# A change to a kernel

A Trainium2 kernel in raw Bass. Each change is traced through the code before it is run; then its result is given, and at the end why.

## The inputs

From the reference program:

~~~python
D_MODEL = 1024
BATCH = 1
SEQ = 512
DEPTH = 1
N_HEADS = 8
HEAD_DIM = 64
ATTN_WIDTH = N_HEADS * HEAD_DIM
KV_RANK = 128
IDX_HEADS = 8
IDX_DIM = 64
TOPK_MAX = 256
Q_BLOCK = 128
CHUNK = 128
GMLP_GROUPS = 4
GMLP_GROUP_DIM = 128
GMLP_WIDTH = GMLP_GROUPS * GMLP_GROUP_DIM
NUM_BUCKETS = 32
MAX_DISTANCE = 128
N_GROUPS = 4
EXPERTS_PER_GROUP = 8
N_EXPERTS = N_GROUPS * EXPERTS_PER_GROUP
TOP_K_INNER = 2
D_FF_EXPERT = 256
EPS = 1e-6
IN_SIZES = (ATTN_WIDTH, KV_RANK, IDX_HEADS * IDX_DIM, IDX_DIM, IDX_HEADS, GMLP_WIDTH, GMLP_WIDTH, D_MODEL, D_MODEL)
IN_COLS = ATTN_WIDTH + KV_RANK + IDX_HEADS * IDX_DIM + IDX_DIM + IDX_HEADS + 2 * GMLP_WIDTH + 2 * D_MODEL
DEPTH_2 = 2
N_HEADS_2 = 16
ATTN_WIDTH_2 = N_HEADS_2 * HEAD_DIM
DILATED_PATTERNS = ((128, 1), (512, 4), (2048, 16))
N_GROUPS_2 = len(DILATED_PATTERNS)
FOX_Q_BLOCK = 128
ROT_DIM = HEAD_DIM // 4
ROPE_THETA = 500000.0
D_FF = -(-8 * D_MODEL // (3 * 256)) * 256
RMS_EPS = 1e-6
NEG_INF = -1e30
def setup_inputs(seed=0):
    out = dict(first_inputs(seed))
    for name, value in second_inputs(seed + 1).items():
        if name != "x":
            out[name + "_2"] = value
    return out
def setup_inputs(seed=0):
    import zlib
    import numpy as np
    out = dict(_drawn_inputs(seed))
    spreads = {}
    factors = {'kv_norm_g': 4.367,
     'ln_v_g': 8.0,
     'ln_v_b': 5.228,
     'b_spatial': 8.0,
     'norm1_g': 3.17,
     'router_expert_b': 2.69,
     'final_norm_g': 4.301,
     'a_norm_2': 8.0,
     'b_norm_2': 6.675,
     'final_norm_2': 7.146,
     'ffn_norm_2': 5.805}
    for name, (base, spread) in spreads.items():
        noise = np.random.default_rng([zlib.crc32(name.encode()), seed]).standard_normal(out[name].shape)
        drawn = base * np.exp(spread * noise) if base else spread * noise
        out[name] = __import__('jax').numpy.asarray(drawn.astype(out[name].dtype))
    for name, factor in factors.items():
        out[name] = (out[name] * factor).astype(out[name].dtype)
    return out
~~~

## The kernel

This version passes the check below. Parts that the changes do not touch are left out, as marked.

~~~python
import concourse.bass as bass
from concourse import mybir
from contextlib import ExitStack
F32 = mybir.dt.float32
F32R = mybir.dt.float32r
I32 = mybir.dt.int32
ALU = mybir.AluOpType
ACT = mybir.ActivationFunctionType
AXX = mybir.AxisListType.X
P = 128
T = 512
NT = T // P
# ... lines 13 to 33 left out
C_IDENT = 0
# ... lines 35 to 45 left out
C_COLS = C_SIN + 128
# ... lines 47 to 60 left out
def two_blocks_kernel(nc, a):
# ... lines 62 to 65 left out
    cst = at("cst", 17, [P, C_COLS])
# ... lines 67 to 148 left out
    both = at("both", AR + 26.75, [P, NT, NE])
# ... lines 150 to 215 left out
    bank = [ctx.enter_context(nc.psum_tensor(f"bank{i}", [P, 512], F32)) for i in range(8)]
    G = bank[0:4]
    TB = bank[4:6]
    SB = bank[6:8]
    S3 = [bank[6], bank[7], bank[2]]
    T3 = [bank[4], bank[5], bank[3]]
    ident = cst[:, C_IDENT:C_IDENT + P]
    ones = cst[:, C_ONES:C_ONES + P]
# ... lines 224 to 238 left out
    dve_step = sem("dve_step")
# ... lines 240 to 243 left out
    nm_rows = sem("nm_rows")
# ... lines 245 to 274 left out
    at_max = sem("at_max")
# ... lines 276 to 353 left out
    ff_down_free = sem("ff_down_free")
# ... lines 355 to 410 left out
    def _(sp):
# ... lines 412 to 429 left out
        sp.dma_start(cst[:, :], a["table"]).then_inc(cst_loaded, 16)
# ... lines 431 to 440 left out
        sp.wait_ge(nm_rows, NT)
# ... lines 442 to 502 left out
        sp.wait_ge(nm_rows, 2 * NT)
# ... lines 504 to 562 left out
              .then_inc(tile_loaded[t], 16)
        for i in range(2):
            load_wide(B_AOUT + 2 + i, a["a_w_out_2"][0], 4 * i, 512)
        def ffn_loads(l):
            w_gu, w_dn = by_k(a["ffn_w_gu_2"][l]), a["ffn_w_down_2"][l]
            for r, chunks in enumerate(FF_ROUNDS):
                n0 = B_FFN[l] + FF_BLOCK[r]
                with sp.Fori(0, chunks // 2) as i:
                    for c in range(2):
                        slot = (n0 + c) % 2
                        dst = shaped(raw, slot, 8)
                        col = P * (FF_CHUNK[r] + c) + 2 * P * i
                        load(n0 + c + 2 * i, slot, [(dst[:, :, 0:P], w_gu[:, :, bass.ds(col, P)]),
                                                    (dst[:, :, P:2 * P], w_gu[:, :, bass.ds(col + FF, P)])])
                for half in range(2):
                    for i in range(2):
                        n = n0 + chunks + 2 * half + i
                        k0, kn = FF_CHUNK[r] + 4 * i, min(4, chunks - 4 * i)
                        dst = shaped(raw, n % 2, 4)
                        src = by_k(w_dn)
                        load(n, n % 2, [(dst[:, k:k + kn // 2, :],
                                         src[:, k0 + k:k0 + k + kn // 2, 512 * half:512 * half + 512])
                                        for k in (0, kn // 2)])
        ffn_loads(0)
        w_b = a["b_w_in_2"][0]
        def fox_load(r, kind):
            load_tall(B_FOX + 3 * r + kind, w_b, kind * D + 256 * r)
        def decay_rows(r):
            sp.dma_start(ncb[r % 2][:, :, :], d_c[QUAD * r:QUAD * r + QUAD, :].partition_broadcast(P))\
              .then_inc(fo_ncb[r % 2], 16)
        fox_load(0, 0)
        fox_load(0, 1)
        sp.wait_ge(phase_done, 3 * 11)
        sp.dma_start(fw_raw[:, :, :], by_k(w_b)[:, :, 3 * D:3 * D + 16]).then_inc(fo_loaded, 16)
        sp.dma_start(fb[:, :], a["b_f_2"][0].partition_broadcast(P)).then_inc(fo_loaded, 16)
        fox_load(0, 2)
        fox_load(1, 0)
        sp.wait_ge(fo_row, 1)
        sp.dma_start(d_c, cT[:, :]).then_inc(fo_row_stored, 16)
        sp.wait_ge(fo_row_stored, 16)
        decay_rows(0)
        decay_rows(1)
        for r in range(1, 4):
            if r > 1:
                fox_load(r, 0)
                sp.wait_ge(at_max, 96 + 16 * (r - 1))
                decay_rows(r)
            fox_load(r, 1)
            fox_load(r, 2)
        for kh in range(2):
            for half in range(2):
                load_wide(B_BOUT + 2 * kh + half, a["b_w_out_2"][0], 4 * kh, 512 * half)
        ffn_loads(1)
        sp.dma_start(gw2[:, :], a["final_norm_2"].partition_broadcast(P)).then_inc(gw2_loaded, 16)
        for t in range(NT):
            sp.wait_ge(nm_rows, 7 * NT + t + 1)
            sp.dma_start(a["out"][0, t * P:(t + 1) * P, :], xn[:, t, :]).then_inc(out_stored, 16)
        sp.wait_ge(out_stored, 16 * NT)
    @block.tensor
    def _(pe):
        def phase_mark():
            pe.drain().then_inc(phase_done, 1)
        def phase_end(k):
            phase_mark()
            pe.wait_ge(phase_done, 3 * k)
        def pass3(out, sta, mov, start, stop):
            pe.matmul(out, sta[0], mov[0], start=start, stop=False)
            pe.matmul(out, sta[0], mov[1], start=False, stop=False)
            return pe.matmul(out, sta[1], mov[0], start=False, stop=stop)
        def narrow(out, sta, split, n, k):
            def high_part():
                return pe.matmul(out, sta[0], split[:, k, :], start=(k == 0), stop=(k == KD - 1))
            def low_part():
                return pe.matmul(out[:, 0:n], sta[1], split[:, k, 0:n], start=False, stop=False)
            if k == 0:
                high_part()
                return low_part()
            low_part()
            return high_part()
        def weights(slot, k):
# ... lines 643 to 648 stand in the diff
            chunk[0] += 1
            if m >= 2:
                pe.wait_ge(turn_free, m - 1)
            for t, src in enumerate(tiles):
                last = pe.transpose(TB[m % 2][:, t * P:(t + 1) * P], src, ident)
            last.then_inc(turned, 1)
        def turn_norm(r, product):
            pe.wait_ge(nm_rows, NT * (r + 1))
            first = chunk[0]
            for c in range(KD + 2):
                if c >= 2:
                    pe.wait_ge(turn_free, first + c - 1)
                    product(c - 2)
                if c < KD:
                    turn([xn[:, t, c * P:(c + 1) * P] for t in range(NT)])
        def by_rows(n, mov_k, act, k0, kn, outs, free, done, start, stop, order=0):
            block_ready(n)
            wh, wl = weights(n % 2, mov_k)
            for t in range(NT):
                if start and free is not None:
                    free(t)
                for k in range(kn):
                    sta = (tokens(act[0], k0 + k, t, order), tokens(act[1], k0 + k, t, order))
                    last = pass3(outs[t][:, :], sta, (wh[:, k, :], wl[:, k, :]), start and k == 0, stop and k == kn - 1)
                if stop:
                    last.then_inc(done, 1)
            if not stop:
                last.then_inc(block_used, 1)
        pe.wait_ge(cst_loaded, 16)
        pe.wait_ge(ws_loaded, 16)
        turn([ws_raw[:, g, :] for g in range(4)])
        hh = (h_high, h_low)
        def in_free(j):
            if 4 <= j < 8:
                pe.wait_ge(misc_copied, j - 3)
            elif j >= 8:
                pe.wait_ge(in_evac, j - 7)
        def tall(n, j0, before=None):
            block_ready(n)
            wh, wl = weights(n % 2, 8)
            for m in range(2):
                if before:
                    before(m)
                in_free(j0 + m)
                for k in range(KD):
                    c = slice(m * P, (m + 1) * P)
                    last = pass3(G[(j0 + m) % 4][:, :], (wh[:, k, c], wl[:, k, c]),
                                 (h_high[:, k, :], h_low[:, k, :]), k == 0, k == KD - 1)
                if m == 0:
                    last.then_inc(in_out, 1)
            return last
        wh, wl = weights(0, 8)
        def misc_product(k):
            if k == 0:
                block_ready(B_MISC)
            for t in range(NT):
                last = pass3(G[t][:, 0:200], (tokens(h_high, k, t, 0), tokens(h_low, k, t, 0)),
                             (wh[:, k, 0:200], wl[:, k, 0:200]), k == 0, k == KD - 1)
                if k == KD - 1:
                    last.then_inc(in_out, 1)
        turn_norm(0, misc_product)
        def bias_row(h):
            if h:
                pe.wait_ge(band_copied, 2 * h)
            pe.matmul(SB[0][:, 0:T], relb_wide[:, h, :], onehot[:, 0:T], start=True, stop=True)
            pe.matmul(SB[1][:, 0:P], relb_wide[:, h, :], onehot[:, T:BAND], start=True, stop=True)\
              .then_inc(band_psum, 1)
        pe.wait_ge(band_vec_loaded, 32)
        pe.wait_ge(relb_wide_done, 1)
        for i in range(2):
            tall(B_Q + i, 4 + 2 * i, lambda m: bias_row(2 * i + m)).then_inc(in_out, 1)
        pe.wait_ge(ck_root, 1)
        turn([misc[:, t, 0:P] for t in range(NT)])
        turn([misc[:, t, P:2 * P] for t in range(NT)])
        for i in range(2):
            tall(B_QI + i, 8 + 2 * i, lambda m: bias_row(4 + 2 * i + m)).then_inc(in_out, 1)
        for kh in range(2):
            by_rows(B_V + kh, 4, hh, 4 * kh, 4, G, lambda t: in_free(12 + t), in_out, kh == 0, kh == 1)
        pe.wait_ge(turn_free, chunk[0])
        pe.wait_ge(in_evac, 8)
        pe.wait_ge(band_copied, 2 * HH)
        def index_scores(unit):
# ... lines 731 to 734 left out
            pe.matmul(SB[unit % 2][:, 0:(qt + 1) * P], qiT[rows, h // 2, qt * P:(qt + 1) * P],
# ... lines 736 to 781 left out
        def attend(base, tile0, q_, k_, v_, sc_, pt_, mask, steps, each, heads=HH):
            deep = 2
            units = NT * heads
            def scores(u):
                qt, h = divmod(u, heads)
                if u >= deep:
                    pe.wait_ge(at_max, base + u - deep + 1)
# ... lines 789 to 793 left out
            def turn_probs(u):
# ... lines 795 to 797 left out
                for kt in range(u // heads + 1):
                    last = pe.transpose(T3[u % deep][:, kt * P:(kt + 1) * P],
                                        sc_[:, u % 3, kt * P:(kt + 1) * P], ident)
# ... lines 801 to 804 left out
                if h == 0 and qt >= 2:
                    pe.wait_ge(at_done, tile0 + qt - 1)
                for kt in range(qt + 1):
                    last = pe.matmul(G[qt % 2][:, h * DH:(h + 1) * DH], pt_[:, u % deep, kt * P:(kt + 1) * P],
                                     v_[:, kt, h * DH:(h + 1) * DH], start=(kt == 0), stop=(kt == qt))
                if h == heads - 1:
                    last.then_inc(at_out, 1)
            def unit(u):
                turn_probs(u)
                if u + deep < units:
                    scores(u + deep)
                if u >= 1:
                    times_values(u - 1)
            for u in range(deep):
                scores(u)
            for u in range(units):
                first = sum(each[:u])
                for step in steps[first:first + each[u]]:
                    step()
                unit(u)
            times_values(units - 1)
            return steps[sum(each):]
        pe.wait_ge(kv_copied, 8)
        pe.wait_ge(turn_free, chunk[0])
        pe.wait_ge(masks_made, 1)
        def late_gate(i, k):
            j, n = 28 + i, B_GATES + 4 + i // 2
            if k == 0 and i % 2 == 0:
                block_ready(n)
            if k == 0 and i >= 2:
                pe.wait_ge(in_evac, j - 5)
            wh, wl = weights(n % 2, 8)
            cc = slice((i % 2) * P, (i % 2 + 1) * P)
            last = pass3(G[2 + i % 2][:, :], (wh[:, k, cc], wl[:, k, cc]),
                         (h_high[:, k, :], h_low[:, k, :]), k == 0, k == KD - 1)
            if k == KD - 1:
                last.then_inc(in_out, 1)
        def picked(qt, h):
            if h == 0:
                pe.wait_ge(ix_masked, qt + 1)
            return slice(0, (qt + 1) * P), idx_r[:, qt, 0:(qt + 1) * P]
        attend(0, 0, qT, KT, V, sc, PT, picked,
               [lambda i=i, k=k: late_gate(i, k) for i in range(8) for k in range(KD)], GATE_STEPS)
        pe.wait_ge(at_done, NT)
        pe.wait_ge(at_copied, 32)
        for m in range(4):
            turn([o_tok[:, t, m * P:(m + 1) * P] for t in range(NT)])
        pe.wait_ge(turn_free, chunk[0])
        pe.wait_ge(g_done, 1)
        phase_end(2)
        for b in range(4):
            block_ready(B_PROJ + b)
            wh, wl = weights((B_PROJ + b) % 2, 4)
            src0 = 0 if b % 2 == 0 else 4
            for m in range(4):
                if b:
                    pe.wait_ge(pj_free, 4 * (b - 1) + m + 1)
                for k in range(4):
                    cc = slice(m * P, (m + 1) * P)
                    last = pass3(G[m][:, :], (wh[:, k, cc], wl[:, k, cc]),
                                 (h_high[:, src0 + k, :], h_low[:, src0 + k, :]), k == 0, k == 3)
                last.then_inc(pj_out, 1)
        phase_mark()
        def rows_out(n0, act, out, free, before=None):
            for half in range(2):
                for kh in range(2):
                    if before and half == 0:
                        before(kh)
                    def wait_free(t):
                        if half:
                            pe.wait_ge(free, t + 1)
                        elif before:
                            pe.wait_ge(pj_free, 13 + t)
                    by_rows(n0 + 2 * half + kh, 4, act, 4 * kh, 4, G, wait_free, out, kh == 0, kh == 1)
        rows_out(B_WOUT, (merged_high, merged_low), wo_out, wo_free, lambda kh: pe.wait_ge(pj_low, 4 * kh + 4))
        phase_mark()
        pe.wait_ge(rt_low_done, 1)
        first = chunk[0]
        for t in range(NT + 1):
            if t < NT:
# ... lines 885 to 895 stand in the diff
                pe.matmul(SB[0][:, t * NE:(t + 1) * NE], ones if q < t else cst[:, C_TRIS:C_TRIS + P],
                          both[:, q, :], start=(q == 0), stop=(q == t))
# ... lines 898 to 903 stand in the diff
        last.then_inc(rt_list, 1)
        phase_end(5)
        m_gath = [m_gath0, m_gath1]
        def rows_come(b, uses):
            pe.wait_ge(m_gath[b], 16 * uses)
        def turn_rows(j, b):
            for k in range(KD):
                last = pe.transpose(TB[b][:, k * R:(k + 1) * R], xg[:, b, k * P:(k + 1) * P], ident[0:R, 0:R])
            last.then_inc(m_turned, 1)
        def turn_he():
            for c in range(2):
                last = pe.transpose(SB[0][:, c * R:(c + 1) * R], he[:, c * P:(c + 1) * P], ident[0:R, 0:R])
            last.then_inc(m_he_turned, 1)
        def up(j, b, before):
            pe.wait_ge(m_xt, j + 1)
            pe.wait_ge(m_high, 2 * j + 2)
            for k in range(KD):
                if k == KD - 1 and before is not None:
                    pe.wait_ge(m_he, before + 1)
                pe.matmul(G[b][:, :], xt[:, b, k, :], up_high[:, b, k, :], start=(k == 0), stop=False)
            if before is not None:
                turn_he()
            pe.wait_ge(m_low, 2 * j + 2)
            for k in range(KD):
                last = pe.matmul(G[b][:, :], xt[:, b, k, :], up_low[:, b, k, :], start=False, stop=(k == KD - 1))
            last.then_inc(m_gu, 1)
        def down(j, b, uses, come=None):
            pe.wait_ge(m_het, j + 1)
            if isinstance(j, int) and j == 0:
                pe.wait_ge(m_first, 48)
                w = w_first[:, 2, :].rearrange("p (k n) -> p k n", k=2)
            else:
                pe.wait_ge(m_dn[b], 16 * uses)
                w = w_ring[b][:, 2, :].rearrange("p (k n) -> p k n", k=2)
            pe.wait_ge(m_y, j + 1)
            for c in range(2):
                for half in range(2):
                    if come and c + half == 2:
                        come()
                    last = pe.matmul(G[2 + half][0:R, :], het[:, c, :], w[:, c, 512 * half:512 * half + 512],
                                     start=(c == 0), stop=(c == 1))
            last.then_inc(m_down, 1)
        n_trips = pe.value_load(trips[0:1, 0:1], min_val=NE // 2, max_val=TRIPS)
        for b in range(2):
            rows_come(b, 1)
            turn_rows(b, b)
        up(0, 0, None)
        rows_come(0, 2)
        turn_rows(2, 0)
        up(1, 1, 0)
        down(0, 0, 1, lambda: rows_come(1, 2))
        with pe.Fori(1, n_trips) as i:
            turn_rows(2 * i + 1, 1)
            up(2 * i, 0, 2 * i - 1)
            down(2 * i - 1, 1, i, lambda: rows_come(0, i + 2))
            turn_rows(2 * i + 2, 0)
            up(2 * i + 1, 1, 2 * i)
            down(2 * i, 0, i, lambda: rows_come(1, i + 2))
        pe.wait_ge(m_he, 2 * n_trips)
        pe.matmul(SB[1][0:R, 0:R], ident[:, 0:R], ident[:, 0:R], start=True, stop=True)
        turn_he()
        down(2 * n_trips - 1, 1, n_trips)
        phase_end(6)
        phase_end(7)
        phase_mark()
        def project(v, i, between=None):
            kind, q = divmod(i, 4)
            pair, kh = divmod(q, 2)
            n = B_DIL + (v * 3 + kind) * 2 + kh
            if pair == 0:
                block_ready(n)
            wh, wl = weights(n % 2, 4)
            for t in (2 * pair, 2 * pair + 1):
                m = 12 * v + 4 * kind + t
                if kh == 0 and m >= 2:
                    pe.wait_ge(dl_evac, m - 1)
                for k in range(4):
                    sta = [tokens(x, 4 * kh + k, t, min(v % 3, 1)) for x in hh]
                    last = pass3(G[2 + t % 2][:, :], sta, (wh[:, k, :], wl[:, k, :]),
                                 kh + k == 0, kh == 1 and k == 3)
                if kh == 1:
                    last.then_inc(dl_out, 1)
                elif t == NT - 1:
                    last.then_inc(block_used, 1)
                if t % 2 == 0 and between:
                    between()
        def turn_qk(v, j):
            kind, m = QK_TURNS[j]
            pe.wait_ge(dl_rot, 2 * v + 1 + kind)
            turn([qk[:, 4 * kind + t, m * P:(m + 1) * P] for t in range(NT)])
        def project_values(v, first, between=None):
            j = 0
            for i in range(first, 12):
                half, whole = TURNS_AFTER.get(i, (0, 0))
                def turn_some(n):
                    nonlocal j
                    for _ in range(n):
                        turn_qk(v, j)
                        j += 1
                def middle(half=half):
                    if between and i == first:
                        between()
                    turn_some(half)
                project(v, i, middle)
                turn_some(whole)
        def first_two(c):
            if c % 4 == 0:
                block_ready(B_DIL + c // 4)
            wh, wl = weights((B_DIL + c // 4) % 2, 4)
            for t in range(2):
                last = pass3(G[2 + t][:, :], [tokens(x, c, t, 0) for x in hh],
# ... lines 1015 to 1020 stand in the diff
        project_values(0, 8)
        unit0 = 32
        for v in range(6):
            g = v % 3
            hu = 2 if g == 0 else 4
            per_tile = HH // hu
            units = NT * per_tile
            def scores(u):
                t, q = divmod(u, per_tile)
                if u >= 2:
                    pe.wait_ge(at_read, unit0 - 32 + u - 1)
                for e in range(hu):
                    h = first_head(q, hu) + 2 * e
                    rows = slice(DH * (h % 2), DH * (h % 2) + DH)
                    q_ = dqT[rows, h // 2, t * P:(t + 1) * P]
                    keys = ([t, t - 1] if t else [0, 0]) if g == 0 else [t]
                    for z, kt in enumerate(keys):
                        o = (e * len(keys) + z) * P
                        last = pe.matmul(SB[u % 2][:, o:o + P], q_, dkT[rows, h // 2, kt * P:(kt + 1) * P],
                                         start=True, stop=True)
                last.then_inc(at_scores, 1)
            def turn_probs(u):
                pe.wait_ge(at_prob, unit0 + u + 1)
                if u >= 2:
                    pe.wait_ge(at_copied, unit0 + u - 1)
                for c in range(4):
                    last = pe.transpose(TB[u % 2][:, c * P:(c + 1) * P], dsc[:, u % 3, c * P:(c + 1) * P], ident)
                last.then_inc(at_turned, 1)
            def times_values(u):
                t, q = divmod(u, per_tile)
                pe.wait_ge(at_copied, unit0 + u + 1)
                if q == 0:
                    pe.wait_ge(at_done, NT * (v + 1) + t - 1)
                for e in range(hu):
                    h = first_head(q, hu) + 2 * e
                    keys = ([t, t - 1] if t else [0, 0]) if g == 0 else [t]
                    for z, kt in enumerate(keys):
                        o = (e * len(keys) + z) * P
                        last = pe.matmul(G[t % 2][:, h * DH:(h + 1) * DH], dPT[:, u % 3, o:o + P],
                                         dV[:, v % 2, kt, h * DH:(h + 1) * DH], start=(z == 0), stop=(z == len(keys) - 1))
                if q == per_tile - 1:
                    last.then_inc(at_out, 1)
            def unit(u):
                turn_probs(u)
                if u + 2 < units:
                    scores(u + 2)
                if u >= 1:
                    times_values(u - 1)
            if v < 5:
                project(v + 1, 0)
            pe.wait_ge(turn_free, chunk[0])
            pe.wait_ge(dl_evac, 12 * (v + 1))
            scores(0)
            scores(1)
            u = 0
            if v < 5:
                for i in range(1, 9):
                    project(v + 1, i)
                    for _ in range(units_after(v)[i]):
                        unit(u)
                        u += 1
                def values_end():
                    times_values(units - 1)
                    pe.wait_ge(at_copied, unit0 + units)
                project_values(v + 1, 9, values_end)
            else:
                for u in range(units):
                    unit(u)
                times_values(units - 1)
            unit0 += units
        phase_end(9)
        pe.wait_ge(mg_done, NT)
        for c in range(KD):
# ... lines 1094 to 1099 stand in the diff
                n0 = B_FFN[l] + FF_BLOCK[r]
                f0 = 22 * l + FF_CHUNK[r]
                down0 = (3 * l + r) * 8
                if r:
                    pe.wait_ge(ff_down_free, down0)
                def first_block(k):
                    if k == 0:
                        pe.wait_ge(low_done, n0 + 1)
                        if f0:
                            pe.wait_ge(ff_mul, f0 - 1)
                    wh, wl = weights(n0 % 2, 8)
                    for m in range(2):
                        cc = slice(m * P, (m + 1) * P)
                        last = pass3(G[m][:, :], (wh[:, k, cc], wl[:, k, cc]), (h_high[:, k, :], h_low[:, k, :]),
                                     k == 0, k == KD - 1)
                    if k == KD - 1:
                        last.then_inc(ff_out, 1)
                def up(i, peeled):
                    for c in range(1 if peeled else 0, 2):
                        pe.wait_ge(low_done, n0 + c + 1 + 2 * i)
                        wh, wl = weights((n0 + c) % 2, 8)
                        if not peeled or f0:
                            pe.wait_ge(ff_mul, f0 + c - 1 + 2 * i)
                        for m in range(2):
                            cc = slice(m * P, (m + 1) * P)
                            for k in range(KD):
                                last = pass3(G[2 * c + m][:, :], (wh[:, k, cc], wl[:, k, cc]),
                                             (h_high[:, k, :], h_low[:, k, :]), k == 0, k == KD - 1)
                            if m == 1:
                                last.then_inc(ff_out, 1)
                if r == 0:
                    turn_norm(4 + 2 * l, first_block)
                else:
                    for k in range(KD):
                        first_block(k)
                up(0, True)
                with pe.Fori(1, chunks // 2) as i:
                    up(i, False)
                for half in range(2):
                    outs = bank[4:8] if half == 0 else bank[0:4]
                    for i in range(2):
                        n = n0 + chunks + 2 * half + i
                        kn = min(4, chunks - 4 * i)
                        if half == 0:
# ... lines 1144 to 1149 stand in the diff
                block_ready(B_FOX)
            wh, wl = weights(B_FOX % 2, 8)
            for m in range(2):
                cc = slice(m * P, (m + 1) * P)
                last = pass3(G[2 + m][:, :], (wh[:, k, cc], wl[:, k, cc]), (h_high[:, k, :], h_low[:, k, :]),
                             k == 0, k == KD - 1)
                if k == KD - 1:
                    last.then_inc(fo_out, 1)
        turn_norm(5, first_fox)
        pe.wait_ge(fo_lowd, 1)
        for t in range(NT):
            for k in range(KD):
                last = narrow(SB[0][:, t * 32:(t + 1) * 32], [tokens(x, k, t, 0) for x in hh], fw_split, 16, k)
        last.then_inc(fo_logit, 1)
        def project_fox(r, i, k):
            kind, m = (i // 2, i % 2) if i < 4 else (2, i - 4)
            j, n = 8 * r + i, B_FOX + 3 * r + kind
            if k == 0 and j >= 2:
                pe.wait_ge(fo_evac, j - 1)
            if k == 0 and m == 0:
                block_ready(n)
            wh, wl = weights(n % 2, 8)
            if kind < 2:
                cc = slice(m * P, (m + 1) * P)
                last = pass3(G[2 + j % 2][:, :], (wh[:, k, cc], wl[:, k, cc]),
                             (h_high[:, k, :], h_low[:, k, :]), k == 0, k == KD - 1)
            else:
                last = pass3(G[2 + j % 2][:, 0:QUAD * DH], [tokens(x, k, m, 0) for x in hh],
                             (wh[:, k, :], wl[:, k, :]), k == 0, k == KD - 1)
            if k == KD - 1:
                last.then_inc(fo_out, 1)
        def out_fox(g, i):
            half, t, k0, kn = out_group(g)
            n = B_BOUT + 2 * (k0 // 4) + half
            if i == 0:
                block_ready(n)
                if g >= 2:
                    pe.wait_ge(bo_free, g - 1)
            wh, wl = weights(n % 2, 4)
            last = pass3(G[2 + g % 2][:, :], [tokens(x, k0 + i, t, 0) for x in (o_high, o_low)],
                         (wh[:, (k0 + i) % 4, :], wl[:, (k0 + i) % 4, :]), i == 0, i == kn - 1)
            if i == kn - 1:
                last.then_inc(bo_out, 1)
        def diagonal(qt, h):
            return slice(qt * P, (qt + 1) * P), causal_r[:, :]
        for k in range(KD):
            project_fox(0, 2, k)
        pe.wait_ge(fo_f, 1)
        for t in range(NT):
            for q in range(t + 1):
                last = pe.matmul(SB[1][0:16, t * P:(t + 1) * P], fz[:, q, :], ones if q < t else cst[:, C_TRI:C_TRI + P],
                                 start=(q == 0), stop=(q == t))
        last.then_inc(fo_c, 1)
        for k in range(KD):
            project_fox(0, 3, k)
        for i in range(4, 8):
            for k in range(KD):
                project_fox(0, i, k)
        pe.wait_ge(fo_row, 1)
        for r in range(4):
            pe.wait_ge(fo_evac, 8 * (r + 1))
            pe.wait_ge(turn_free, chunk[0])
            if r < 3:
                steps = [lambda i=i, k=k: project_fox(r + 1, i, k) for i in range(8) for k in range(KD)]
            else:
                steps = [lambda g=g, i=i: out_fox(g, i) for g in range(16) for i in range(out_group(g)[3])]
            rest = attend(96 + 16 * r, 28 + NT * r, fqT[r % 2], fkT[r % 2], fV[r % 2], fsc, fPT, diagonal,
# ... lines 1217 to 1222 stand in the diff
                turn([fo_tok[:, t, m * P:(m + 1) * P] for t in range(NT)])
        for step in rest[len(rest) // 2:]:
            step()
        pe.wait_ge(turn_free, chunk[0])
# ... lines 1227 to 1232 stand in the diff
        phase_end(14)
    @block.scalar
    def _(act):
        def phase_mark():
            act.drain().then_inc(phase_done, 1)
        def phase_end(k):
            phase_mark()
            act.wait_ge(phase_done, 3 * k)
        def split_high(n, slot, uses):
            act.wait_ge(raw_loaded[slot], 32 * uses)
            act.activation(w_high[:, slot, :], raw[:, slot, :], ACT.Copy).then_inc(high_done, 1)
        def ahead(n):
            if n + 2 < N_BLOCKS:
                split_high(n + 2, n % 2, (n + 2) // 2 + 1)
        halves = [0]
        def half_read():
            halves[0] += 1
            act.wait_ge(block_used, halves[0])
        def norm_tile(q, t, ready, count):
            act.wait_ge(ready, count)
            act.activation(xn[:, t, :], X[:, t, :], ACT.Square, accum_out=ss[:, t:t + 1]).then_inc(nm_squares, 1)
            act.wait_ge(nm_squares, q + 1)
            act.activation(rms[:, t:t + 1], ss[:, t:t + 1], ACT.Sqrt, bias=eps_col[:, :], scale=1.0 / D)\
               .then_inc(nm_root, 1)
        def root_table():
            act.activation(eps_root[:, :], eps_col[:, :], ACT.Sqrt)
        chunk = [0]
        def turned_high(dst, scale=None):
            m = chunk[0]
            chunk[0] += 1
            act.wait_ge(turned, m + 1)
            kw = {} if scale is None else {"scale": scale}
            act.activation(dst, TB[m % 2][:, :], ACT.Copy, **kw).then_inc(turn_high, 1)
        def turned_norm(g):
            for c in range(KD):
                turned_high(h_high[:, c, :], None if g is None else gcol[:, g, c:c + 1])
        vecs = [(gcol[:, i, :], v) for i, v in enumerate([a["norm1_g"][0], a["norm2_g"][0], a["a_norm_2"][0],
                                                          a["ffn_norm_2"][0], a["b_norm_2"][0], a["ffn_norm_2"][1]])]
        for dst, v in vecs:
            act.dma_start(dst, v.rearrange("(k p) -> p k", p=P), allow_slow_non_contiguous=True).then_inc(vec_loaded, 16)
        act.dma_start(kvg[:, :], a["kv_norm_g"][0].rearrange("(p o) -> p o", o=1)).then_inc(vec_loaded, 16)
        act.dma_start(ids[:, :], a["pairs"]).then_inc(vec_loaded, 16)
        act.wait_ge(eps_made, 1)
        root_table()
        for t in range(NT):
            norm_tile(t, t, tile_loaded[t], 16)
        split_high(0, 0, 1)
        act.wait_ge(vec_loaded, 16 * 8)
        chunk[0] += 1
        for c in range(KD):
            turned_high(h_high[:, c, :], gcol[:, 0, c:c + 1])
            if c == 1:
                split_high(1, 1, 1)
        act.wait_ge(in_out, 4)
        ahead(B_MISC)
        act.wait_ge(ck_mean, 1)
        act.activation(rms[:, :], msq[:, :], ACT.Sqrt).then_inc(act_step, 1)
        def take(j, dst, func, **kw):
            act.wait_ge(in_out, j + 1)
            act.activation(dst, G[j % 4][:, :], func, **kw).then_inc(in_evac, 1)
        for i in range(2):
            for m in range(2):
                take(4 + 2 * i + m, qT[:, 2 * i + m, :], ACT.Copy, scale=-SCALE)
            ahead(B_Q + i)
        chunk[0] += 2
        for i in range(2):
            for m in range(2):
                take(8 + 2 * i + m, qiT[:, 2 * i + m, :], ACT.Copy)
            ahead(B_QI + i)
        half_read()
        ahead(B_V)
        act.wait_ge(band_stored, 16)
        for t in range(NT):
            take(12 + t, vtok[:, t, :], ACT.Gelu_apprx_tanh, accum_out=ln_sum[:, t:t + 1])
        ahead(B_V + 1)
        for i in range(4):
            for unit in range(6 * i, 6 * i + 6):
                k = (unit // HH + 2) * P
                act.wait_ge(ix_scores, unit + 1)
                if unit >= 2:
                    act.wait_ge(ix_added, unit - 1)
                act.activation(sc[:, unit % 2, 0:k], SB[unit % 2][:, 0:k], ACT.Relu).then_inc(ix_relu, 1)
# ... lines 1315 to 1336 left out
        def attend(base, sc_, pt_, groups, empty, blocks, heads=HH):
# ... lines 1338 to 1342 left out
            def unit(u):
                k = (u // heads + 1) * P
                act.wait_ge(at_max, base + u + 1)
# ... lines 1346 to 1397 left out
        for t in range(NT):
            for g in range(2):
                act.wait_ge(turned, chunk[0] + 1)
                act.activation(h_high[:, 4 * g:4 * g + 4, t * P:(t + 1) * P],
                               TB[chunk[0] % 2][:, :].rearrange("p (k n) -> p k n", k=4), ACT.Copy)\
# ... lines 1403 to 1409 left out
        def turned_he(j):
            act.wait_ge(m_he_turned, j + 1)
            act.activation(het[:, :, :], SB[0][:, 0:2 * R].rearrange("p (c n) -> p c n", c=2), ACT.Copy)\
# ... lines 1413 to 1421 left out
        def rows_high(j, b):
# ... lines 1423 to 1425 left out
            act.activation(xt[:, b, :, 0:R], TB[b][:, :].rearrange("p (k n) -> p k n", k=KD), ACT.Copy)\
# ... lines 1427 to 1462 left out
        for i, (second, t) in enumerate(TWO_NORMS):
            if second:
                norm_tile(2 * NT + i, t, nm_rows, 2 * NT + TWO_NORMS.index((0, t)) + 1)
# ... lines 1466 to 1490 left out
        for v in range(6):
# ... lines 1492 to 1497 left out
            def copy(u):
                act.wait_ge(at_turned, unit0 + u + 1)
                act.activation(dPT[:, u % 3, :], TB[u % 2][:, :], ACT.Copy).then_inc(at_copied, 1)
            def unit(u):
                act.wait_ge(at_max, unit0 + u + 1)
# ... lines 1503 to 1541 left out
        def swiglu(l):
            for r, chunks in enumerate(FF_ROUNDS):
# ... lines 1544 to 1556 left out
                for half in range(2):
# ... lines 1558 to 1560 left out
                    if r == 2 and half:
                        for t in range(NT):
                            norm_tile(NT * (5 + 2 * l) + t, t, ff_down_free, (3 * l + r) * 8 + 4 + t + 1)
# ... lines 1564 to 1621 left out
    def _(dve):
# ... lines 1623 to 1640 left out
        def turned_low(dst, high, scale=None):
# ... lines 1642 to 1645 left out
            if scale is None:
                last = sub(dst, TB[m % 2][:, :], high.bitcast(F32))
            else:
                last = dve.scalar_tensor_tensor(out=dst, in0=TB[m % 2][:, :], scalar=scale,
                                                in1=high.bitcast(F32), op0=ALU.mult, op1=ALU.subtract)
            last.then_inc(turn_free, 1)
        def turned_chunk():
# ... lines 1653 to 1655 left out
            return TB[m % 2]
        def norm_tile(q, t, dst, wide=None, turned=False):
# ... lines 1658 to 1670 left out
            last.then_inc(nm_rows, 1)
# ... lines 1672 to 1676 left out
        def bias_row(h):
            dve.wait_ge(band_psum, h + 1)
            dve.tensor_scalar(band[:, h, 0:T], SB[0][:, :], -1.0, None, ALU.mult).then_inc(band_copied, 1)
            dve.tensor_scalar(band[:, h, T:BAND], SB[1][:, 0:P], -1.0, None, ALU.mult).then_inc(band_copied, 1)
# ... lines 1681 to 1684 left out
        dve.tensor_copy(ident_r[:, :], ident)
        dve.tensor_scalar(causal_r[:, :], cst[:, C_CAUSAL + 3 * P:C_CAUSAL + 4 * P], -1.0, None, ALU.mult)\
# ... lines 1687 to 1689 left out
        mul(ws_t[:, :, :], src[:, :].rearrange("p (g i) -> p g i", g=4),
            cst[:, C_TRI:C_TRI + P].unsqueeze(1).broadcast_to([P, 4, P])).then_inc(turn_free, 1)
# ... lines 1692 to 1734 left out
        causal = cst[:, C_CAUSAL + 3 * P:C_CAUSAL + 4 * P]
# ... lines 1736 to 1774 left out
        def attend(base, tile0, sc_, bias, out, groups=None, between=None, heads=HH):
# ... lines 1776 to 1782 left out
            def unit(u):
# ... lines 1784 to 1788 left out
                dve.tensor_tensor_reduce(sc_[:, u % 3, 0:k], S3[u % deep][:, 0:k], bias(t, h, k), 1.0, -TAKEN,
                                         ALU.add, ALU.min, nmx[:, u:u + 1]).then_inc(at_max, 1)
# ... lines 1791 to 1834 left out
        for t in range(NT):
            for g in range(2):
# ... lines 1837 to 1839 left out
                sub(h_low[part], TB[chunk[0] % 2][:, :].rearrange("p (k n) -> p k n", k=4),
# ... lines 1841 to 1856 left out
        def first_max(dst, x, n, i):
            step(reduce(row(i), x, ALU.max))
            step(dve.tensor_tensor(out=dst, in0=x, in1=wide(i, n), op=ALU.is_equal))
            step(mul(dst, dst, cst[:, C_RANK:C_RANK + n].unsqueeze(1).broadcast_to([P, NT, n])))
# ... lines 1861 to 1897 left out
        dve.tensor_copy(cum[:, :, :], SB[0][:, 0:NT * NE].rearrange("p (t e) -> p t e", e=NE))
        step(dve.tensor_copy(cnt[:, :], SB[1][:, 0:NE]))
# ... lines 1900 to 1911 left out
        slots = cst[:, C_SLOT:C_SLOT + NE]
# ... lines 1913 to 1933 left out
        for c in range(2 * NT):
            dve.tensor_scalar(row_hot[:, c, :], cst[:, C_SLOT:C_SLOT + R], row_of[:, c // NT, c % NT:c % NT + 1],
                              id_less[:, c:c + 1], ALU.is_equal, ALU.mult)
        dve.tensor_tensor(out=slot_hot[:, :, :],
                          in0=cst[:, C_SLOT:C_SLOT + SLOTS].unsqueeze(1).broadcast_to([P, 2 * NT, SLOTS]),
                          in1=posf[:, :, :].rearrange("p k t -> p (k t)").unsqueeze(2).broadcast_to([P, 2 * NT, SLOTS]),
                          op=ALU.is_equal).then_inc(rt_hot, 1)
        step(dve.tensor_tensor(out=slotf[:, :, :], in0=ends[0:1, :].unsqueeze(1).broadcast_to([1, SLOTS - NE, NE]),
                               in1=cst[0:1, C_SLOT:C_SLOT + SLOTS - NE].unsqueeze(2).broadcast_to([1, SLOTS - NE, NE]),
                               op=ALU.is_le))
        dve.wait_ge(rt_list, 1)
        dve.tensor_scalar(slot_rows[:, :], SB[0][0:R, 0:SLOTS], float(OOB), None, ALU.add).then_inc(rt_slots, 1)
        dve.tensor_copy(slote[:, 0:NE], cst[0:1, C_SLOT:C_SLOT + NE])
# ... lines 1947 to 1949 left out
        step(dve.tensor_scalar(slote[:, 0:TRIPS], cst[0:1, C_SLOT:C_SLOT + 2 * TRIPS:2], cnt[0:1, 0:1], None,
# ... lines 1951 to 1958 left out
        def rows(j, b):
            dve.wait_ge(m_xt_high, j + 1)
            sub(xt[:, b, :, R:2 * R], TB[b][:, :].rearrange("p (k n) -> p k n", k=KD),
# ... lines 1962 to 2034 left out
        def rotate(v, kind):
# ... lines 2036 to 2039 left out
            cos = cst[:, C_COS + 64 * order:C_COS + 64 * order + 32].rearrange("p (a f) -> p a f", f=8)\
                .unsqueeze(2).broadcast_to([P, 4, 8, 8])
            sin = cst[:, C_SIN + 64 * order:C_SIN + 64 * order + 32].rearrange("p (a f) -> p a f", f=8)\
# ... lines 2043 to 2058 left out
        for v in range(6):
# ... lines 2060 to 2073 left out
            for u in range(units):
# ... lines 2075 to 2083 left out
                dve.scalar_tensor_tensor(out=view, in0=SB[u % 2][:, :].rearrange("p (e w) -> p e w", e=hu),
                                         scalar=SCALE, in1=cst[:, m0:m0 + w].unsqueeze(1).broadcast_to([P, hu, w]),
# ... lines 2086 to 2090 left out
                dve.tensor_scalar(nmx[:, cols], mx[:, cols], -1.0, None, ALU.mult)\
                   .then_inc(at_max, 1)
# ... lines 2093 to 2133 left out
        def swiglu(l):
            for r, chunks in enumerate(FF_ROUNDS):
# ... lines 2136 to 2144 left out
                for half in range(2):
                    outs = bank[4:8] if half == 0 else bank[0:4]
                    for t in range(NT):
                        dve.wait_ge(ff_down_out, (3 * l + r) * 8 + 4 * half + t + 1)
                        x = X[:, t, 512 * half:512 * half + 512]
                        add(x, outs[t][:, :], x).then_inc(ff_down_free, 1)
# ... lines 2151 to 2162 left out
        z = SB[0][:, 0:128].rearrange("p (t h) -> p t h", h=32)
# ... lines 2164 to 2171 left out
        dve.tensor_copy(cT[:, :], SB[1][0:16, :]).then_inc(fo_row, 1)
        def add_fox(g):
            half, t, _, _ = out_group(g)
# ... lines 2175 to 2191 left out
        for g in range(16, 24):
            add_fox(g)
            half, t, _, _ = out_group(g)
# ... lines 2195 to 2202 left out
    def _(pool):
# ... lines 2204 to 2327 left out
~~~

## The check

Each version is built for the chip and then run in the instruction-level simulator with its race detector on. The run must end, and the outputs must be finite and agree with the reference within bounds. A version can fail by a data race, a semaphore race, a deadlock, NaN or inf, wrong values, a read of memory that it has not written, or a refusal by the build. The simulator fills memory that was never written with NaN and refuses most reads of bytes that still belong to an earlier tile.

## Change 1, to the kernel above

~~~diff
--- before.py
+++ after.py
@@ -643,6 +643,9 @@
             return shaped(w_high, slot, k), shaped(w_low, slot, k)
         def block_ready(n):
             pe.wait_ge(low_done, n + 1)
+        def keep_clock(n, place=SB[1]):
+            for _ in range(n):
+                pe.matmul(place[:, :], ident, cst[:, 0:512], start=True, stop=True)
         chunk = [0]
         def turn(tiles):
             m = chunk[0]
@@ -885,11 +888,14 @@
                 pe.wait_ge(nm_rows, NT + t + 1)
                 for g in range(2):
                     turn([xn[:, t, c * P:(c + 1) * P] for c in range(4 * g, 4 * g + 4)])
+            if t == 0:
+                keep_clock(4)
             if t:
                 pe.wait_ge(turn_free, first + 2 * t)
                 for k in range(KD):
                     last = narrow(G[t - 1][:, 0:72], [tokens(x, k, t - 1, 0) for x in hh], rt_split, 36, k)
                 last.then_inc(rt_out, 1)
+        keep_clock(8, TB[0])
         pe.wait_ge(rt_both, 1)
         for t in range(NT):
             for q in range(t + 1):
@@ -898,6 +904,7 @@
         for q in range(NT):
             last = pe.matmul(SB[1][:, 0:NE], ones, both[:, q, :], start=(q == 0), stop=(q == NT - 1))
         last.then_inc(rt_cum, 1)
+        keep_clock(13, TB[0])
         pe.wait_ge(rt_hot, 1)
         for c in range(2 * NT):
             last = pe.matmul(SB[0][0:R, 0:SLOTS], row_hot[:, c, :], slot_hot[:, c, :], start=(c == 0), stop=(c == 2 * NT - 1))
@@ -1015,6 +1022,8 @@
                              (wh[:, c % 4, :], wl[:, c % 4, :]), c == 0, c == KD - 1)
                 if c == KD - 1:
                     last.then_inc(dl_out, 1)
+        pe.wait_ge(nm_rows, 2 * NT + 3)
+        keep_clock(4)
         turn_norm(3, first_two)
         for i in range(2, 8):
             project(0, i)
@@ -1094,6 +1103,7 @@
             turn([xn[:, t, c * P:(c + 1) * P] for t in range(NT)])
         pe.wait_ge(turn_free, chunk[0])
         rows_out(B_AOUT, hh, ao_out, ao_free)
+        keep_clock(4)
         phase_end(10)
         def swiglu(l):
             for r, chunks in enumerate(FF_ROUNDS):
@@ -1144,6 +1154,8 @@
                             pe.wait_ge(ff_low, f0 + 4 * i + kn)
                         by_rows(n, 4, (act_high, act_low), 4 * i, kn, outs, None, ff_down_out, i == 0, i == 1)
         swiglu(0)
+        pe.wait_ge(ff_down_free, 8 * 2 + 4)
+        keep_clock(5)
         phase_end(11)
         def first_fox(k):
             if k == 0:
@@ -1217,6 +1229,9 @@
                           steps, FOX_STEPS if r < 3 else OUT_STEPS, QUAD)
             for step in rest[:len(rest) // 2] if r == 3 else rest:
                 step()
+            if r < 3:
+                pe.wait_ge(at_max, 96 + 16 * (r + 1))
+                keep_clock(3)
             pe.wait_ge(at_done, 28 + NT * (r + 1))
             pe.wait_ge(at_copied, 96 + 16 * (r + 1))
             for m in range(2):
@@ -1227,6 +1242,7 @@
         for g in range(16, 24):
             for i in range(2):
                 out_fox(g, i)
+        keep_clock(6)
         phase_mark()
         phase_end(13)
         swiglu(1)
~~~

### Trace

1. The hunks, in order.
 - `keep_clock(n, place=SB[1])`: n fp32 matmuls of `ident` by `cst[:, 0:512]` into all of bank 7 by default, `start=True, stop=True`, no increment.
 - Router: `keep_clock(4)` at t == 0 (bank 7), and `keep_clock(8, TB[0])` after the loop (bank 4).
 - After `rt_cum`: `keep_clock(13, TB[0])` (bank 4).
 - Before `turn_norm(3, first_two)`: wait `nm_rows` >= 2 * NT + 3, then 4 into bank 7.
 - After `rows_out(B_AOUT, ...)`: 4 into bank 7.
 - After `swiglu(0)`: wait `ff_down_free` >= 20, then 5 into bank 7.
 - Fox loop, r < 3: wait `at_max` >= 96 + 16 * (r + 1), then 3 into bank 7.
 - After the last `out_fox`: 6 into bank 7.

2. Operands. `ident` is `cst[:, 0:128]`, so the stationary side is 128 by 128. The moving side has 512 columns. Is `cst` that wide? `causal = cst[:, C_CAUSAL + 3 * P:C_CAUSAL + 4 * P]` puts at least 4 * 128 columns inside it, and `C_COLS = C_SIN + 128`, so 512 fits. The output is 512 fp32 = 2048 bytes, one bank, which the Trainium skill (PSUM) gives as the limit of one matmul. Both operands are slices of one tensor and share a dtype. `pe.matmul(SB[1][0:R, 0:R], ident[:, 0:R], ident[:, 0:R], ...)` is the same kind of operation.

3. Who writes those 512 columns? One DMA, `sp.dma_start(cst[:, :], a["table"]).then_inc(cst_loaded, 16)`, fills the whole tensor, and the tensor engine passes `pe.wait_ge(cst_loaded, 16)` before its first turn. Could another buffer overlay part of `cst` later? The address map is left out. Every printed writer targets another name, and `ident`, `C_TRI`, `C_COS` and the masks are read as late as the dilated and Fox phases. The printed lines show no overwrite. The products go to scratch only, so their values matter only if a bank is read before being rewritten.

4. Bank 7 in the router. Its last earlier readers are the first attention's `S3[u % deep]` with deep = 2, so odd units read bank 7. Before the router stand `pe.wait_ge(at_copied, 32)` and `phase_end(2)`, whose third mark comes from the vector engine. The projections and `rows_out` between use `G`, banks 0 to 3. Then `keep_clock(4)` writes bank 7, and the next use is `pe.matmul(SB[1][:, 0:NE], ones, both[:, q, :], start=(q == 0), ...)`, again on the tensor engine. The Trainium skill (TensorE) states that matmuls start and complete in program order, so the real sum lands later and its `start` overwrites. The vector read `dve.tensor_copy(cnt[:, :], SB[1][:, 0:NE])` comes after all the new writes, through `rt_cum`. No group is open in bank 7 when the new `start=True` clears its bits.

5. Bank 4 after the router loop. With first = F, the turns are chunks F to F+7, two per t. At t = 1 the wait is F+2; at t = 2, F+4; at t = 4, F+8. Question: can the scalar or vector engine still be reading TB[0]? The count F+8 means that all eight chunks have had their `turn_free`. The vector instruction behind it, `sub(h_low[part], TB[chunk[0] % 2]...`, reads the high part that the scalar engine makes from the same bank; its remaining operand and its wait are left out, but reuse of a bank by `turn` also waits only on `turn_free`, at m - 1. After t = 4 nobody holds TB[0]. The logits live in `G[t - 1][:, 0:72]`, banks 0 to 3, so a vector read of them is in another bank.

6. The 13 in bank 4 after `rt_cum`. The vector engine then reads SB[0] and SB[1], banks 6 and 7, to fill `cum` and `cnt`. Bank 4 is disjoint from both, whereas the default place would have met that read. The next user of bank 4 is `turn_rows(0, 0)`, after `phase_end(5)`, on the same engine; the scalar reader of it waits on `m_turned` and the vector reader on `m_xt_high`, behind the later transposes.

7. Wait for 2 * NT + 3 = 11 on `nm_rows`. Norm 0 leaves 4, norm 1 leaves 8, and the eight tiles of `TWO_NORMS` take it to 16. The following `turn_norm(3, ...)` waits for NT * 4 = 16 with no tensor work between except the scratch matmuls. Could 11 depend on something the tensor engine has yet to do? The existing 16 would then depend on it too, since nothing the norms could use is issued between. The increments come from the vector engine's `last.then_inc(nm_rows, 1)` alone, so no second producer meets the wait.

8. Bank 7 at that point. Its last users are the vector read of `cnt` and the dummy matmul of the expert phase, both before `phase_end(6)` and `phase_end(7)`. Next, dilated `scores(1)` writes SB[1] on the tensor engine, and the vector engine reads only after `at_scores`. Each used block is written with `start=True`. The vector lines between phases 6 and 8 are partly left out; no printed line there has bank 7 as an operand.

9. After `rows_out(B_AOUT, ...)`. The last dilated scores in bank 7 were read before `phase_end(9)`. The output sums are in banks 0 to 3, so adds still running there do not touch bank 7. `phase_end(10)` drains the queue afterwards.

10. After `swiglu(0)`. Half 0 of a round uses `outs = bank[4:8]`, so t = 3 is bank 7, and each vector add carries `.then_inc(ff_down_free, 1)`. Round 0 ends at 8, round 1 at 16, and round 2's half 0 ends at 20. The wait is 8 * 2 + 4 = 20, exactly the release of bank 7 by `add(x, outs[t][:, :], x)` with t = 3. Half 1 goes on in banks 0 to 3. A value of 19 would have left bank 7 in use; 20 does not. All its matmuls were issued before the wait, so no cycle forms.

11. Fox loop. There are NT * QUAD = 16 units per r. The printed base is 96 + 16 * r, and each unit adds one at `tensor_tensor_reduce(... S3[u % deep] ...)`. For r = 0 the wait is 112, which is unit 15, itself a bank 7 unit; for r = 1 it is 128, for r = 2 it is 144. Does the base really equal 96? The first attention gives 32; the dilated passes give 16 + 8 + 8 = 32 per three, twice, so 64. The sum is 96. The increment sits on the instruction that reads bank 7, and later work on the scores is in `fsc`. `project_fox` writes banks 2 and 3; `T3[0]` and `T3[1]` are banks 4 and 5. So bank 7 has no reader.

12. Can 112 be reached there? `attend` has issued scores for all 16 units, and all turns and `times_values(units - 1)`, before returning. `pe.wait_ge(at_done, 28 + NT * (r + 1))` just behind needs the same units finished, so the new wait adds no dependency. The next r's `scores(1)` rewrites bank 7 in queue order.

13. The final `keep_clock(6)`. At r = 3 the new wait is skipped, but `pe.wait_ge(at_copied, 96 + 16 * (r + 1))` = 160 is passed. A copy follows a turn of the probabilities, which follow the score maximum, so bank 7 was read. `out_fox` uses banks 2 and 3. `phase_mark` and `phase_end(13)` precede `swiglu(1)`, whose half 0 reuses bank 7 with `start` at k == 0.

14. Weighing. No fault emerged. The riskiest new access is the write of bank 7 after `swiglu(0)`, beside a vector engine still draining sums; `pe.wait_ge(ff_down_free, 8 * 2 + 4)` closes it, and `at_max` does the same in the Fox loop. The residue is an unseen overlay of `cst` or an unprinted reader of bank 7. The forecast is that the version passes.

Verdict before the run: it passes the check (chance of passing: 93 in 100).

### Result

The version passed the check. It also gave the right result on a Trainium2 chip.

## Why change 1 passed

A near version failed with a data race:

~~~text
PsumBankConflict: PSUM bank conflict (core 0): DVE READ(bank7) and the earlier PE WRITE(bank7) both use PSUM bank 7, partitions 0-31, and nothing orders them: the earlier instruction is PE instruction #1728 and engine DVE is only synchronized with PE instructions through #1718.
Prior Instruction I-3041 :  PE Matmult out=[dt.float32@bank7_set:[[512, 128], [1, 512]]] in=[dt.float32@cst_50_set:[[1864, 128], [1, 512]], dt.float32@cst_50_set:[[1864, 128], [1, 128]]] start_tensor_calc=True stop_tensor_calc=True tile_size=(128, 128) tile_position=(0, 0) 
[cut]
~~~

From that version to this one:

~~~diff
--- before.py
+++ after.py
@@ -644,7 +644,7 @@
         def block_ready(n):
             pe.wait_ge(low_done, n + 1)
-        def keep_clock(n):
+        def keep_clock(n, place=SB[1]):
             for _ in range(n):
-                pe.matmul(SB[1][:, :], ident, cst[:, 0:512], start=True, stop=True)
+                pe.matmul(place[:, :], ident, cst[:, 0:512], start=True, stop=True)
         chunk = [0]
         def turn(tiles):
@@ -896,5 +896,5 @@
                     last = narrow(G[t - 1][:, 0:72], [tokens(x, k, t - 1, 0) for x in hh], rt_split, 36, k)
                 last.then_inc(rt_out, 1)
-        keep_clock(8)
+        keep_clock(8, TB[0])
         pe.wait_ge(rt_both, 1)
         for t in range(NT):
@@ -905,5 +905,5 @@
             last = pe.matmul(SB[1][:, 0:NE], ones, both[:, q, :], start=(q == 0), stop=(q == NT - 1))
         last.then_inc(rt_cum, 1)
-        keep_clock(13)
+        keep_clock(13, TB[0])
         pe.wait_ge(rt_hot, 1)
         for c in range(2 * NT):
~~~

The delicate place is `keep_clock(13, TB[0])`, issued straight after `last.then_inc(rt_cum, 1)`. That increment releases the vector engine to read `SB[0]` and `SB[1]`, including `dve.tensor_copy(cnt[:, :], SB[1][:, 0:NE])`, while the tensor engine goes on with the scratch matmuls. With `TB[0]` they write bank 4, away from banks 6 and 7. Bank 4 is free there, because the t = 4 pass waited for `first + 8`, all eight chunk releases.

The near version used the default bank 7. Its message has a full-bank PE write from `cst` at #1728, with DVE synchronized only through #1718. Ten instructions past the synchronized point fits one of the 13 matmuls behind the `rt_cum` increment, and the DVE read is likely the `cnt` copy; the message names neither source line. The earlier eight matmuls precede the `rt_cum` increment in tensor order, so moving them to `TB[0]` was not what removed this race.

The rule is from the PSUM skill page and the message: two engines on one bank and quadrant must be ordered, whichever bytes they use. The other calls can keep bank 7 because its earlier readers are covered by waits that the tensor engine passes first, such as `pe.wait_ge(ff_down_free, 8 * 2 + 4)`.

The trace in hindsight. The forecast was right. Step 6 decided it: it placed the 13 matmuls beside the vector reads of banks 6 and 7 and noted that the default place would have met that read, which the near run then showed. Step 5 supplied the other half, bank 4 released at F + 8. Recounted: 11 and 16 for `nm_rows`, 20 for `ff_down_free`, 96 + 16 = 112 for `at_max`, and 160 for `at_copied` all hold. Steps 3, 4, 5 and 8 rested partly on left-out lines: the address map, the third phase mark, the wait inside the low split, and vector lines between phases 6 and 8. The pass settles the overlay and unseen-reader doubts for the simulated run, and the chip run gave the right result.

To carry over. When scratch matmuls are added behind a matmul whose increment releases a reader, check that their PSUM bank is not one that the released engine reads, since that semaphore orders nothing issued after it. For scratch work placed elsewhere, find the wait that covers the bank's last reader.
